# A change to a kernel

A Trainium2 kernel in raw Bass. Each change is traced through the code before it is run; then its result is given, and at the end why.

## The inputs

From the reference program:

~~~python
D_MODEL = 1024
BATCH = 1
SEQ = 512
DEPTH = 2
BLOCK = 128
A_HEADS = 8
A_HEAD_DIM = 64
A_WIDTH = A_HEADS * A_HEAD_DIM
DILATED = ((128, 1), (512, 4), (2048, 16))
B_WIDTH = D_MODEL - A_WIDTH
SCONV_WIDTH = 3
IN_SPLITS = (A_WIDTH, A_WIDTH, A_WIDTH, B_WIDTH, B_WIDTH, B_WIDTH)
IN_WIDTH = sum(IN_SPLITS)
RET_HEADS = 4
RET_KDIM = D_MODEL // RET_HEADS
RET_VDIM = 2 * D_MODEL // RET_HEADS
RET_CHUNK = 128
ROPE_BASE = 10000.0
D_FF = 2816
FFN_CONV_WIDTH = 3
EPS = 1e-6
N_EVEN = (DEPTH + 1) // 2
N_ODD = DEPTH // 2
HEAD_DIM = 64
NSA_HEADS = 8
NSA_KV_HEADS = 2
NSA_GROUP = NSA_HEADS // NSA_KV_HEADS
SB_HEADS = 8
CMP_BLOCK = 32
CMP_STRIDE = 16
SLC_BLOCK = 64
SLC_TOPK = 16
WINDOW = 512
WIN_QBLOCK = 128
SLC_QCHUNK = 64
SB_QBLOCK = 128
CONV_WIDTH = 3
ROPE_THETA = 10000.0
RMS_EPS = 1e-6
NEG_INF = -1e30
FORCE_BONUS = 1e4
NSA_WIDTH = NSA_HEADS * HEAD_DIM
KV_WIDTH = NSA_KV_HEADS * HEAD_DIM
SB_WIDTH = SB_HEADS * HEAD_DIM
IN_WIDTH_2 = sum(IN_SPLITS_2)
def setup_inputs(seed=0):
    out = dict(first_inputs(seed))
    for name, value in second_inputs(seed + 1).items():
        if name != "x":
            out[name + "_2"] = value
    return out
def setup_inputs(seed=0):
    import zlib
    import numpy as np
    out = dict(_drawn_inputs(seed))
    spreads = {}
    factors = {'even_q_gain': 8.0,
     'even_k_gain': 8.0,
     'ret_gn_gain': 5.057,
     'g_pre_mix_2': 2.805,
     'ck_pe_2': 8.0,
     'ck_b1_2': 26.536,
     'cv_pe_2': 8.0,
     'cv_b1_2': 35.29,
     'g_post_mix_2': 3.507,
     'g_pre_ffn_2': 3.097,
     'conv_b_2': 5.909,
     'g_post_ffn_2': 4.352}
    for name, (base, spread) in spreads.items():
        noise = np.random.default_rng([zlib.crc32(name.encode()), seed]).standard_normal(out[name].shape)
        drawn = base * np.exp(spread * noise) if base else spread * noise
        out[name] = jnp.asarray(drawn.astype(out[name].dtype))
    for name, factor in factors.items():
        out[name] = (out[name] * factor).astype(out[name].dtype)
    return out
~~~

## The kernel

This version passes the check below. Parts that the changes do not touch are left out, as marked.

~~~python
import math
from collections import namedtuple
from contextlib import ExitStack
import numpy as np
import concourse.bass as bass
from concourse import mybir
F32 = mybir.dt.float32
F32R = mybir.dt.float32r
I32 = mybir.dt.int32
ALU = mybir.AluOpType
ACT = mybir.ActivationFunctionType
AX = mybir.AxisListType
S = 512
NQ = 4
DT = 8
FT = 22
EPS = 1e-6
NEG = -1e30
RING = 4
# ... lines 20 to 32 left out
for _name, _n in (("ident", 128), ("ones", 128), ("tri", 128), ("neg", 128), ("rot", 128), ("blk", 2), ("mhalf", 64),
                  ("causal", 512), ("cadd", 124), ("c01", 124), ("invf", 1)):
    CST[_name] = _at
    _at += _n
# ... lines 37 to 42 stand in the diff
    def tell(self, *events, by=1):
        self.count += by
        for event in events:
            assert self.at.setdefault(event, self.count) == self.count, event
        return self.handle
class Queue:
    def __init__(self, engine):
        self.engine, self.seen = engine, {}
    def wait_ge(self, flag, event):
        if self.engine is None:
            return
        v = flag.at[event]
        if self.seen.get(id(flag), 0) < v:
            self.seen[id(flag)] = v
            self.engine.wait_ge(flag.handle, v)
# ... lines 58 to 85 left out
def weights(D):
# ... lines 87 to 94 left out
    def ffn(f):
        u = W.stationary(D[f"w_up{f}"], 0, [("up", f, "g")], 40)
        W.stationary(D[f"w_up{f}"], u, [("up", f, i) for i in range(5, 2 * FT)], DT)
        W.stationary(D[f"w_down{f}"], 0, [("down", f, j) for j in range(DT)], FT)
# ... lines 99 to 123 left out
class Kit:
# ... lines 125 to 135 left out
    def xh(self, j):
        return self.XH[:, j * S:(j + 1) * S]
    def xl(self, j):
        return self.XL[:, j * S:(j + 1) * S]
    def x(self, j):
        return self.X[:, j * S:(j + 1) * S]
    def tmp(self, i):
        return self.TMP[:, i * S:(i + 1) * S]
# ... lines 144 to 154 left out
    def cs(self, name, n=128):
        return self.C[:, CST[name]:CST[name] + n]
    def vec(self, name, i=0):
        return self.VC[:, VEC[name] + i:VEC[name] + i + 1]
    def up(self, i):
# ... lines 160 to 164 left out
    def bank(self, event):
        return self.BK[self.place.get(event, 0)]
def bc(ap, dims):
    return bass.AP(ap.tensor, ap.offset, [list(ap.ap[0])] + [list(d) for d in dims])
def memory(nc, ctx):
    K = Kit()
    def sb(name, n, dt=F32):
        return ctx.enter_context(nc.sbuf_tensor(name, [128, n], dt))
    K.X = sb("x", DT * S)
    at = nc.sbuf_base
    K.XH = sb("xh", DT * S, F32R)
    K.XM = nc.alloc_sbuf_tensor_at("xm", [128, DT * S], F32, offset=at)
    K.XL = sb("xl", DT * S, F32R)
    K.RB = sb("ring", RING * UNIT)
    K.WH = sb("wh", SPLIT * HALF, F32R)
    K.WL = sb("wl", SPLIT * HALF, F32R)
    at = nc.sbuf_base
    K.BIG = sb("big", 22528)
    K.BIGR = nc.alloc_sbuf_tensor_at("bigr", [128, 22528], F32R, offset=at)
    at = nc.sbuf_base
    K.PP = sb("pp", 10 * S)
    PPR = nc.alloc_sbuf_tensor_at("ppr", [128, 10 * S], F32R, offset=at)
    at = nc.sbuf_base
    K.TMP = sb("tmp", 5 * S)
    K.TMPR = nc.alloc_sbuf_tensor_at("tmpr", [128, 5 * S], F32R, offset=at)
    K.ROPE = sb("rope", 2 * S)
    K.RSB = sb("rs", S)
    K.C = sb("cst", NCST)
    K.SM = sb("sm", 256)
    K.VC = sb("vec", NVEC)
    K.BK = [ctx.enter_context(nc.psum_tensor(f"bank{i}", [128, 512], F32)) for i in range(8)]
    K.F = Flags(*[Flag(ctx.enter_context(nc.semaphore(f"s_{name}"))) for name in FLAGS])
    K.place = {}
    B, BR, PP = K.BIG, K.BIGR, K.PP
    K.Q = [K.big(j * S) for j in range(8)]
    K.VT = B[:, 4096:6144]
    K.BT = [K.big(6144 + j * S) for j in range(4)]
    K.DIL, K.RT = K.big(20640), K.bigr(21152)
    K.HL = PPR[:, 2048:2240]
    K.POSI = PP[:, 0:S].bitcast(I32)
    K.GA = [K.big(j * S) for j in range(16)]
    K.OA = [K.big(8192 + j * S) for j in range(16)]
    K.RQ = [K.big(16384 + j * S) for j in range(4)]
    K.RV = B[:, 18432:20480]
    K.WT = [K.big(20480 + j * S) for j in range(4)]
    K.cosr, K.sinr = PP[:, 2048:2560], PP[:, 2560:3072]
    K.NQT = [K.big(j * S) for j in range(4)]
    K.KSL, K.KWN, K.KC, K.VCB = K.big(2048), K.big(2560), K.big(3072, 544), K.big(3616, 544)
    K.kcr, K.vcr = (t.rearrange("p (n r) -> p n r", r=16) for t in (K.KC, K.VCB))
    K.TM = K.big(4160, 1120)
    K.tmq = K.TM.rearrange("p (q n) -> p q n", q=NQ)
    K.SBQ = [K.big(5280 + j * S) for j in range(4)]
    K.SBK = [K.big(7328 + j * S) for j in range(4)]
    K.SBV, K.CS = K.big(9376, 2048), K.big(19616, 1024)
    K.GM = [K.big(11424 + j * S) for j in range(16)]
    K.ropes = [K.KC[:, 16:528], *K.NQT, K.KSL, K.KWN]
    K.hid, K.gates = K.big(20640, 128), K.big(20896, 96)
    K.gv = K.gates.rearrange("p (q n) -> p q n", q=NQ)
    K.kcc, K.vcc = K.big(20992, 64), B[0:64, 21056:21184]
    off = {3: 0, 2: 128, 1: 384, 0: 768}
    K.SPB = [K.big(2048 + off[0]), K.big(3328 + off[0]), K.big(20640 + off[0]), K.CS[:, 0:512]]
    K.SPH = [{kt: K.bigr(o + off[kt], S - 128 * kt) for kt in (1, 2, 3)} for o in (2048, 3328, 20640)]
    K.SPH.append({1: K.bigr(20128, 384), 2: K.bigr(4608, 256), 3: K.bigr(20512, 128)})
    K.SPL = [{kt: K.TMPR[:, o + off[kt]:o + off[kt] + S - 128 * kt] for kt in (1, 2, 3)} for o in (0, 768, 1536)]
    K.SPL.append({1: K.bigr(21920, 384), 2: K.TMPR[:, 2304:2560], 3: K.bigr(22304, 128)})
    K.TN = K.bigr(4864, 256)
# ... lines 231 to 247 left out
        for m, parts in enumerate((((3, 1, 0),), ((3, 2, 0),), ((2, 1, 0), (0, 1, 384)), ((2, 2, 0), (0, 2, 384)),
                                   ((1, 1, 0), (1, 2, 256)))):
# ... lines 250 to 268 left out
GAIN = {("e",): ("even_norm", 0), ("f", 0): ("ffn_norm", 0), ("r",): ("odd_norm", 0), ("f", 1): ("ffn_norm", 8),
# ... lines 270 to 281 left out
def build(nc, D, out):
    with ExitStack() as ctx:
        K = memory(nc, ctx)
        K.D, K.out, K.W = D, out, weights(D)
# ... lines 286 to 291 left out
        def _(e):
            sync_program(e, Queue(e), K)
        @block.scalar
        def _(e):
            scalar_program(e, Queue(e), K)
        @block.vector
        def _(e):
            vector_program(e, Queue(e), K)
        @block.gpsimd
        def _(e):
            gpsimd_program(e, Queue(e), K)
        @block.tensor
        def _(e):
            tensor_program(e, Queue(e), K)
def sync_program(e, q, K):
    F, W = K.F, K.W
    e.dma_start(K.x(0), K.D["x"][:, 0:S]).then_inc(F.x0.tell("x", by=16), 16)
    for u, (src, width, pieces) in enumerate(W.units):
        if u >= RING:
            before = W.units[u - RING][2]
# ... lines 312 to 334 left out
def tensor_program(e, q, K):
    F, W, BK = K.F, K.W, K.BK
    vacated = {}
    at = [-1, 0]
    turn = [[5, 6, 7], 0]
    def empty(b):
        for flag, event in vacated.get(b, ()):
            q.wait_ge(flag, event)
    def next_bank():
        b = turn[0][turn[1] % len(turn[0])]
        turn[1] += 1
        return b
    def take():
        if at[1] == 0:
            at[0] += 1
        p, c = at[0], at[1]
        at[1] = (at[1] + 1) % 4
        return p, c
    def high(o, p, c, oh, start):
        if c == 0:
            q.wait_ge(F.hi, ("piece", p))
        e.matmul(o, K.wh(p, c * 128, 128), oh, start=start, stop=False, skip_group_check=True)
        if c == 0:
            q.wait_ge(F.lo, ("piece", p))
        e.matmul(o, K.wl(p, c * 128, 128), oh, start=False, stop=False, skip_group_check=True)
    def low(o, p, c, ol, stop, *events):
        m = e.matmul(o, K.wh(p, c * 128, 128), ol, start=False, stop=stop, skip_group_check=True)
        if c == 3:
            events += (("piece", p),)
        if events:
            m.then_inc(F.proj.tell(*events), 1)
    def xn(s):
        def oh(k):
            q.wait_ge(F.act, ("xh", s, k))
            return K.xh(k)
        def ol(k):
            q.wait_ge(F.dve, ("xl", s, k))
            return K.xl(k)
        return oh, ol
    def steps(key, nk, operand, freed, b=None, hooks={}):
        b = next_bank() if b is None else b
        K.place[key] = b
        for k in range(nk):
            oh = operand[0](k)
            if k == 0:
                empty(b)
            p, c = take()
            high(BK[b][:, :], p, c, oh, k == 0)
            low(BK[b][:, :], p, c, operand[1](k), k == nk - 1, *([("tile", *key)] if k == nk - 1 else []))
            if k in hooks:
                hooks[k]()
            if k < nk - 1:
                yield
        vacated[b] = [(freed, ("freed", *key))]
        yield
# ... lines 390 to 398 stand in the diff
                    K.place[(*key, m)] = b
                    vacated[b] = [(F.dve, ("freed", *key, m))]
                parts.append(take())
                high(BK[b][:, :], *parts[m], oh, k == 0)
            ol = operand[1](k)
            for m, b in enumerate(banks):
                low(BK[b][:, :], *parts[m], ol, k == nk - 1, *([("tile", *key, m)] if k == nk - 1 else []))
            if k in hooks:
                hooks[k]()
    def by_token(key, n, s, flag, hooks={}):
        for k in range(DT):
# ... lines 410 to 412 left out
            q.wait_ge(F.act, ("xh", s, k))
            q.wait_ge(F.dve, ("xl", s, k))
            for i in range(NQ):
# ... lines 416 to 425 left out
                events = [("tile", *key, i)] if k == DT - 1 else []
                if i == NQ - 1:
                    events.append(("piece", p))
                if events:
                    m.then_inc(F.proj.tell(*events), 1)
            if k in hooks:
                hooks[k]()
    def sums(s, slot, b=2, apart=None):
        q.wait_ge(F.pool if s in POOLED else F.dve, ("sq", s))
        q.wait_ge(F.cst, "cst")
        empty(b)
        vacated[b] = [(F.dve, ("ms", s))]
        for i in range(NQ):
            m = e.matmul(BK[b][:, i:i + 1], K.tmp(slot)[:, i * 128:(i + 1) * 128], K.cs("ones", 1), start=i == 0,
                         stop=apart is None and i == NQ - 1, skip_group_check=True)
        if apart is not None:
            q.wait_ge(F.act, ("sq", s, DT - 1))
            for i in range(NQ):
                m = e.matmul(BK[b][:, i:i + 1], K.tmp(apart)[:, i * 128:(i + 1) * 128], K.cs("ones", 1), start=False,
                             stop=i == NQ - 1, skip_group_check=True)
        m.then_inc(F.stat.tell(("sums", s)), 1)
    def spread(s, at, b, freed, event):
        q.wait_ge(F.pool, ("rsn", s))
        empty(b)
        vacated[b] = [(freed, event)]
        for i in range(NQ):
            m = e.matmul(BK[b][:, i * 128:(i + 1) * 128], bc(K.SM[:, at + i:at + i + 1], [[0, 128]]), K.cs("ident"),
                         start=True, stop=True, skip_group_check=True)
        m.then_inc(F.stat.tell(("spread", s)), 1)
    def norm(s, first=1, second=3):
        return {first: lambda: sums(s, (DT - 1) % 3), second: lambda: spread(s, 224, 3, F.act, ("rs", s))}
    def square_sums(j):
        q.wait_ge(F.act, ("qksq", j))
        for i in range(NQ):
            m = e.matmul(BK[4][:, 16 * i + 2 * j:16 * i + 2 * j + 2], K.tmp(j % 5)[:, i * 128:(i + 1) * 128],
                         K.cs("blk", 2), start=j == 0 and i == 0, stop=j == 7, skip_group_check=True)
        m.then_inc(F.stat.tell(("qksq", j)), 1)
    def fills(gens):
        gens = list(gens)
        def fill(n):
            while n > 0 and gens:
                try:
                    next(gens[0])
                    n -= 1
# ... lines 470 to 476 stand in the diff
            if t < n:
                if steps[t].early is not None:
                    cmp_turn(L[1], steps[t].early)
                for pair in steps[t].pairs:
                    for i, u in enumerate(pair):
# ... lines 482 to 486 left out
                        m = e.matmul(BK[i][:, u.at:u.at + w], u.q[r, u.qt * 128:w], u.k[r, 0:w], start=True, stop=True,
                                     skip_group_check=True)
# ... lines 489 to 493 left out
            if 0 <= t - 2 < n:
                for i in range(2):
                    q.wait_ge(F.dve, ("p", L, t - 2, i))
                    empty(2 + i)
                    for pair in steps[t - 2].pairs:
                        u = pair[i]
                        for c in range(u.at, u.at + (u.qt + 1) * 128, 128):
                            m = e.transpose(BK[2 + i][:, c:c + 128], K.pr(2 * (t - 2) + i)[:, c:c + 128], K.cs("ident"))
                    m.then_inc(F.attn.tell(("turned", L, t - 2, i)), 1)
                    vacated[2 + i] = [(F.act, ("pt", L, t - 2, i))]
# ... lines 504 to 510 stand in the diff
                    e.matmul(BK[4][:, :], K.vcc, K.cp(step.cmp)[0:64, :], start=True, stop=False,
                             skip_group_check=True).then_inc(F.attn.tell(("cmpv", L[1], step.cmp)), 1)
                q.wait_ge(F.act, step.pairs[0][0].vready)
                for pair in step.pairs:
                    for kt in range(pair[0].qt + 1):
                        for i, u in enumerate(pair):
                            q.wait_ge(F.act, ("pt", L, t - 3, i))
                            c = u.at + kt * 128
                            m = e.matmul(BK[4][u.base:u.base + 64, u.qt * 128:(u.qt + 1) * 128], u.v(kt),
                                         K.pt(2 * (t - 3) + i)[:, c:c + 128], start=u.start and kt == 0,
# ... lines 521 to 527 stand in the diff
        q.wait_ge(F.dve, ("cmp", l))
        empty(b)
        for i in range(NQ):
            c0 = (4 * j + i) * 64
            m = e.transpose(BK[b][0:64, i * 128:(i + 1) * 128], K.CS[:, c0:c0 + 64], K.cs("ident"))
        m.then_inc(F.attn.tell(("ct", l, j)), 1)
        vacated[b] = [(F.act, ("ct", l, j))]
# ... lines 535 to 548 left out
    m.then_inc(F.attn.tell("qkrow"), 1)
    fill = fills(steps(("ec", i), DT, xn(s), F.dve) for i in range(12))
    fill(8)
    q.wait_ge(F.act, "qkrow")
    for n, j in enumerate((0, 4, 1, 5, 2, 6, 3, 7)):
        b = n % 4
        empty(b)
        p, c = take()
# ... lines 557 to 559 left out
        m = e.matmul(BK[b][:, :], K.wh(p, c * 128, 128), K.RT, start=True, stop=True)
        if c == 3:
            m.then_inc(F.proj.tell(("piece", p), ("sel", j)), 1)
# ... lines 563 to 572 stand in the diff
    def mixed_low(k):
        q.wait_ge(F.dve, ("ol", "e", k))
        return K.bigr(12288 + k * S)
# ... lines 576 to 578 left out
    def hidden(f):
        def oh(k):
            q.wait_ge(F.act, ("hh", f, k))
            return K.bigr(k * S)
        def ol(k):
            q.wait_ge(F.dve, ("hl", f, k))
            return K.bigr((FT + k) * S)
        return oh, ol
# ... lines 587 to 600 stand in the diff
        for part in range(2):
            tile(("rqk", h, 2 * which + part), DT, xn(s), F.dve)
    def ret_stats(h):
        sums(("rh", h), 4, b=4)
    def ret_spread(h):
        spread(("rh", h), 64, 4, F.dve, ("of", h, 3))
    last = [turn[0][(turn[1] - 1 - i) % 6] for i in range(6)]
    group(("r", "g"), DT, xn(s), sorted((4, 5, 6, 7), key=lambda b: -last.index(b)), norm(s))
    turn[0] = [5, 6, 7]
    by_token(("rv", 0), 512, s, F.act)
    for h in range(4):
        for kt in range(NQ):
            w = S - kt * 128
            empty(kt)
            for part in range(2):
                for which in range(2):
                    q.wait_ge(F.pool, ("rot", h, which, part))
                m = e.matmul(BK[kt][:, 0:w], K.RQ[2 + part][:, kt * 128:(kt + 1) * 128], K.RQ[part][:, kt * 128:S],
                             start=part == 0, stop=part == 1)
            m.then_inc(F.attn.tell(("rs", h, kt)), 1)
# ... lines 621 to 638 left out
    def gated(k):
        q.wait_ge(F.act, ("oh", k))
        return K.bigr(k * S)
    def gated_low(k):
        q.wait_ge(F.dve, ("ol", k))
# ... lines 644 to 649 left out
    ffn(1, False)
    for l in range(2):
        s = ("n", l)
        def rotated(r):
            b = 2 + (r + 1) % 2
            q.wait_ge(F.dve, ("ra", l, r))
            empty(b)
# ... lines 657 to 663 stand in the diff
        tile(("n", l, 6), DT, xn(s), F.dve)
        rotated(2)
        rotated(3)
        tile(("n", l, 7), DT, xn(s), F.dve)
        rotated(4)
        turn[0] = [5, 6, 7]
        for i in range(2):
# ... lines 671 to 673 left out
            else:
                q.wait_ge(F.dve, ("freed", "n", l, "g", 1))
            q.wait_ge(F.dve, ("pe", l))
            empty(i)
            for part in range(2):
                u = W.raws["w1", l, 2 * i + part]
                q.wait_ge(K.landed(u), ("unit", u))
                for n in range(16):
                    for kv in range(2):
                        r = slice(64 * kv, 64 * kv + 64)
                        m = e.matmul(BK[i][r, 32 * part:32 * part + 32], K.slot(u)[r, n * 64:(n + 1) * 64],
                                     c[r, 2 * part:2 * part + 32, n], start=part == 0 and n == 0, stop=n == 15,
                                     skip_group_check=True)
                m.then_inc(F.attn.tell(("cmp", l, i, part), ("unit", u)), 1)
# ... lines 688 to 691 left out
        def compressed():
            w2 = K.VC[:, VEC["w2"] + 128 * l:VEC["w2"] + 128 * l + 128]
            for kv in range(2):
# ... lines 695 to 698 left out
                e.matmul(BK[4][r, 0:31], w2[r, 0:64], K.hid[r, 64:95], start=True, stop=True,
                         skip_group_check=True).then_inc(F.attn.tell(("kc", l, kv)), 1)
                q.wait_ge(F.act, ("gel", l, 1))
                empty(5 + kv)
                e.matmul(BK[5 + kv][32 * kv:32 * kv + 31, 0:64], K.hid[r, 96:127], w2[r, 64:128], start=True, stop=True,
                         skip_group_check=True).then_inc(F.attn.tell(("vc", l, kv)), 1)
# ... lines 705 to 707 left out
        q.wait_ge(F.act, ("kcc", l))
        for g in range(4):
# ... lines 710 to 713 left out
            for i in range(NQ):
                c0 = (g % 2 * 4 + i) * 64
                m = e.matmul(BK[b][:, c0:c0 + 64], K.NQT[g][:, i * 128:(i + 1) * 128], K.kcc, start=True, stop=True,
                             skip_group_check=True)
            if g % 2:
                m.then_inc(F.attn.tell(("cmps", l, b)), 1)
                vacated[b] = [(F.dve, ("cs", l, b))]
        for j in range(8):
# ... lines 722 to 728 stand in the diff
            r, b = slice(64 * kv, 64 * kv + 64), n % 4
            q.wait_ge(F.dve, ("freed", "sb", l, 4 + j))
            empty(b)
            e.matmul(BK[b][:, 0:S - kt * 128], K.SBK[j][r, kt * 128:(kt + 1) * 128], K.SBQ[j][r, kt * 128:S], start=True,
                     stop=True, skip_group_check=True).then_inc(F.attn.tell(("z", l, n)), 1)
        def sb_acc(n):
# ... lines 735 to 745 left out
            for k2 in range(kt + 1, 4):
                w2 = S - k2 * 128
                e.matmul(BK[b][:, w - w2:w], K.TN[:, 128:256], K.SPH[m][k2], start=False, stop=False, skip_group_check=True)
                i = e.matmul(BK[b][:, w - w2:w], K.TN[:, 128:256], K.SPL[m][k2], start=False, stop=True,
                             skip_group_check=True)
            i.then_inc(F.attn.tell(("acc", l, n)), 1)
            vacated[b] = [(F.act, ("w", l, n))]
        def sb_pv(n):
            j, kt, kv = n // 8, 3 - n % 8 // 2, n % 2
            h, base = 2 * j + kv, 64 * kv
# ... lines 756 to 767 stand in the diff
                sb_z(2 * t + 1)
            fill(2)
            if 0 <= t - 1 < 16:
                sb_acc(2 * t - 2)
                sb_acc(2 * t - 1)
            fill(2)
            if 0 <= t - 2 < 16:
# ... lines 775 to 781 stand in the diff
        def merged_low(k):
            q.wait_ge(F.dve, ("yl", l, k))
            return K.bigr((8 + k) * S)
        both = xn(("y", l))
# ... lines 786 to 793 left out
def scalar_program(e, q, K):
    F, W, BK = K.F, K.W, K.BK
    nxt = [0]
    def hi_to(p):
        while nxt[0] <= min(p, len(W.pieces) - 1):
# ... lines 799 to 807 left out
            e.activation(K.wh(i, 0, w), K.raw(i), ACT.Copy, bias=0.0, scale=1.0).then_inc(F.hi.tell(("piece", i)), 1)
    def hi_for(key):
        hi_to(W.ahead(key))
    def prescale(s, j):
        e.activation(K.xh(j), K.x(j), ACT.Copy, bias=0.0, scale=K.vec(GAIN[s][0], GAIN[s][1] + j)).then_inc(
            F.act.tell(("xh", s, j)), 1)
    def square(s, j, src):
        e.activation(K.tmp(j % 3), src, ACT.Square, bias=0.0, scale=1.0).then_inc(F.act.tell(("sq", s, j)), 1)
    def rs_row(s):
        q.wait_ge(F.stat, ("spread", s))
        e.activation(K.RSB[:, :], BK[3][:, :], ACT.Copy, bias=0.0, scale=1.0).then_inc(F.act.tell(("rs", s)), 1)
    def group(key, n, feed, hooks={}, nk=DT, ahead=3):
        for k in range(ahead):
            feed(k)
        for k in range(nk):
            if ahead == 3:
                hi_to(W.first[key] + ((k + 1) * n - 1) // 4 + 3)
            if k + ahead < DT:
                feed(k + ahead)
            hi_to(W.first[key] + ((k + 1) * n - 1) // 4 + 3)
            if k in hooks:
                hooks[k]()
    def nothing(j):
# ... lines 831 to 836 left out
    def by_token(key, n, dst, s, accum=None, hooks={}):
# ... lines 838 to 910 left out
    def qk_high():
        q.wait_ge(F.pool, "qkrs")
        q.wait_ge(F.dve, "qkzero")
        e.activation(bc(K.HL, [[48, 4], [1, 16]]), bc(K.SM[:, 64:128], [[16, 4], [1, 16]]), ACT.Copy, bias=0.0,
                     scale=1.0).then_inc(F.act.tell("qkhigh"), 1)
# ... lines 916 to 947 left out
    def ffn(f, late, feed):
# ... lines 949 to 998 left out
    def ret_square(h):
        for m in range(4):
            q.wait_ge(F.dve, ("oa", h, m))
            e.activation(K.tmp(1 + m), K.OA[4 * h + m], ACT.Square, bias=0.0, scale=1.0).then_inc(F.act.tell(("rsq", h, m)), 1)
    def ret_out(h, m):
        q.wait_ge(F.dve, ("og", h, m))
        e.activation(K.bigr((4 * h + m) * S), K.tmp(m), ACT.Copy, bias=0.0, scale=1.0).then_inc(
# ... lines 1006 to 1008 left out
    for h in range(4):
        for m in range(4):
            hi_for(("rg", h, m))
            q.wait_ge(F.dve, ("freed", "rg", h, m))
            e.activation(K.GA[4 * h + m], K.GA[4 * h + m], ACT.Silu, bias=0.0, scale=1.0).then_inc(
# ... lines 1014 to 1019 left out
    group(("ro", "g"), 3, nothing, {5 + m: lambda m=m: ret_out(3, m) for m in range(4)}, 16)
    residual(("ro",), ("f", 1))
    ffn(1, False, nothing)
    residual(("down", 1), ("n", 0))
    def post(s, key):
        for j in range(DT):
            hi_for((*key, j))
            q.wait_ge(F.proj, ("tile", *key, j))
# ... lines 1028 to 1044 stand in the diff
        for i in range(5, 8):
            hi_for(("n", l, i))
        for i in range(2):
            q.wait_ge(F.attn, ("cmp", l, i, 1))
            e.activation(K.hb(i), BK[i][:, 0:64], ACT.Copy, bias=0.0, scale=1.0).then_inc(F.act.tell(("hb", l, i)), 1)
# ... lines 1050 to 1052 left out
            e.activation(K.hid[:, 64 + 32 * i:95 + 32 * i], K.hid[:, 32 * i:32 * i + 31], ACT.Gelu_apprx_tanh,
                         bias=K.SM[:, 160 + i:161 + i], scale=1.0).then_inc(F.act.tell(("gel", l, i)), 1)
        def compressed():
            for kv in range(2):
# ... lines 1057 to 1059 left out
                e.activation(K.vcc[r, 64 * kv:64 * kv + 64], BK[5 + kv][r, 0:64], ACT.Copy, bias=0.0,
                             scale=1.0).then_inc(F.act.tell(("vcc", l, kv), *([("vcc", l)] if kv else [])), 1)
            q.wait_ge(F.dve, ("zero", l))
            e.activation(K.kcc[0:64, 0:31], BK[4][0:64, 0:31], ACT.Copy, bias=0.0, scale=1.0).then_inc(
                F.act.tell(("kc0", l)), 1)
            e.activation(K.kcc[64:128, 32:63], BK[4][64:128, 0:31], ACT.Copy, bias=0.0, scale=1.0).then_inc(
# ... lines 1066 to 1068 left out
        q.wait_ge(F.act, ("freed", "tm", l, 3))
        e.activation(K.gv, K.tmq[:, :, 256:280], ACT.Exp, bias=0.0, scale=-1.0).then_inc(F.act.tell(("gexp", l)), 1)
        q.wait_ge(F.dve, ("csub", l))
        c2d = bc(K.CS, [[32, 32], [1, 31]])
        e.activation(c2d, c2d, ACT.Exp, bias=0.0, scale=1.0).then_inc(F.act.tell(("cexp", l)), 1)
# ... lines 1074 to 1082 left out
        for t in range(18):
            pair = (2 * t, 2 * t + 1)
            kt = 3 - t % 4
            if t < 16:
                if t and (t - 1) % 4 < 3:
                    for n in (2 * t - 2, 2 * t - 1):
# ... lines 1089 to 1092 left out
                        e.activation(K.SPH[m % 4][kt1], K.pr(n)[:, 0:S - kt1 * 128], ACT.Copy, bias=0.0, scale=1.0).then_inc(
                            F.act.tell(("sph", l, n)), 1)
                for n in pair:
                    a = K.pr(n)[:, 0:S - kt * 128]
                    q.wait_ge(F.dve, ("zmin", l, n))
                    e.activation(a, a, ACT.Exp, bias=0.0, scale=1.0).then_inc(F.act.tell(("zexp", l, n)), 1)
                for n in pair:
                    a = K.pr(n)[:, 0:S - kt * 128]
                    q.wait_ge(F.act, ("zexp", l, n))
                    e.activation(a, a, ACT.Ln, bias=K.cs("ones", 1), scale=1.0).then_inc(F.act.tell(("zln", l, n)), 1)
            merge_to(fill_nsa(22) + 4 * (t + 1))
            if 0 <= t - 1 < 16:
                for n in (2 * t - 2, 2 * t - 1):
# ... lines 1106 to 1109 left out
                    e.activation(K.pt(n)[:, 0:w], BK[n % 4][:, 0:w], ACT.Exp, bias=0.0, scale=1.0).then_inc(
# ... lines 1111 to 1114 left out
            if 0 <= t - 2 < 16 and (t - 2) % 4 == 3:
                j = (t - 2) // 4
                q.wait_ge(F.attn, ("pv", l, 2 * t - 3))
                e.activation(K.SBQ[j], BK[4][:, :], ACT.Copy, bias=0.0, scale=1.0).then_inc(F.act.tell(("os", l, j)), 1)
        split(("y", l), [(K.SBQ[j], F.act, ("os", l, j)) for j in range(4)], 4)
        for m in range(DT):
            for i in range(2):
                q.wait_ge(F.dve, ("freed", "gm", l, m + 8 * i))
                e.activation(K.GM[m + 8 * i], K.GM[m + 8 * i], ACT.Sigmoid, bias=0.0, scale=1.0).then_inc(
                    F.act.tell(("sig", l, m + 8 * i)), 1)
            hi_for(("y", l, 2 * m + 1))
# ... lines 1126 to 1133 stand in the diff
    def lo_to(p):
        while nxt[0] <= min(p, len(W.pieces) - 1):
            i = nxt[0]
            nxt[0] += 1
# ... lines 1138 to 1143 left out
    def prescale(s, j):
        q.wait_ge(F.act, ("xh", s, j))
        e.scalar_tensor_tensor(out=K.xl(j), in0=K.x(j), scalar=K.vec(GAIN[s][0], GAIN[s][1] + j),
                               in1=K.xh(j).bitcast(F32), op0=ALU.mult, op1=ALU.subtract).then_inc(
            F.dve.tell(("xl", s, j)), 1)
    def add_squares(s, j, final):
        q.wait_ge(F.act, ("sq", s, j))
        if j > 1:
            q.wait_ge(F.dve, ("sqa", s, j - 1))
        e.tensor_tensor(K.tmp(j % 3), K.tmp(j % 3), K.tmp((j - 1) % 3), ALU.add).then_inc(
            F.dve.tell(("sqa", s, j), *([("sq", s)] if j == final else [])), 1)
    def mean_square(s, n, b=2, width=NQ):
        q.wait_ge(F.stat, ("sums", s))
        e.tensor_scalar(K.SM[:, 0:width], BK[b][:, 0:width], 1.0 / n, EPS, ALU.mult, ALU.add).then_inc(
            F.dve.tell(("ms", s)), 1)
    def group(key, n, feed, hooks={}, nk=DT, ahead=3):
        for k in range(ahead):
            feed(k)
        for k in range(nk):
            if k + ahead < DT:
                feed(k + ahead)
            lo_to(W.first[key] + ((k + 1) * n - 1) // 4 + 3)
            if k in hooks:
                hooks[k]()
    def nothing(j):
        pass
    def norm(s):
        return {1: lambda: mean_square(s, DT * 128)}
# ... lines 1172 to 1177 left out
        e.tensor_tensor(dst, K.bank(key)[:, :], K.RSB[:, :], ALU.mult).then_inc(F.dve.tell(("freed", *key), *events), 1)
    def by_token(key, hooks={}):
# ... lines 1180 to 1226 left out
        key = ("e", "g", j) if j < 3 else ("e", j)
# ... lines 1228 to 1275 left out
    def sconv(f):
        j, part = f // 3, f % 3
        c, t = K.tmp(2 * j % 4), K.tmp((2 * j + 1) % 4)
        w = [K.vec("sconv", 3 * j + n) for n in range(3)]
        key = ("ec", f)
# ... lines 1281 to 1287 left out
            e.tensor_tensor(c, c, K.bank(key)[:, :], ALU.mult).then_inc(F.dve.tell(("freed", *key)), 1)
# ... lines 1289 to 1301 left out
            e.tensor_tensor(K.BT[j], t, K.bank(key)[:, :], ALU.mult).then_inc(F.dve.tell(("freed", *key), ("bt", j)), 1)
    done = [0]
# ... lines 1304 to 1336 left out
    def ffn(f, late, feed):
# ... lines 1338 to 1402 left out
    def rotate(h, which):
        keys = [("r", "g", 2 * which + i) if h == 0 else ("rqk", h, 2 * which + i) for i in range(2)]
        for i in range(2):
            q.wait_ge(F.proj, ("tile", *keys[i]))
        if h or which:
            q.wait_ge(F.pool, ("rot", h if which else h - 1, 1 - which, 1))
        if h and which == 0:
# ... lines 1410 to 1420 stand in the diff
            e.tensor_scalar(K.SM[:, 148 + i:149 + i], K.SM[:, 144 + i:145 + i], -1.0 / 512, None, ALU.mult).then_inc(
                F.dve.tell(("mean", h, i)), 1)
            v = K.RV[:, i * S:(i + 1) * S]
            q.wait_ge(F.dve, ("mean", h, i))
            e.tensor_scalar(v, v, K.SM[:, 148 + i:149 + i], None, ALU.add).then_inc(F.dve.tell(("rvc", h, i)), 1)
    def ret_out(h, m):
        n = 4 * h + m
        if m == 0:
            q.wait_ge(F.stat, ("spread", ("rh", h)))
# ... lines 1430 to 1435 left out
        e.tensor_tensor(K.tmp(m), K.tmp(m), K.GA[n], ALU.mult).then_inc(F.dve.tell(("og", h, m)), 1)
    def ret_low(h, m):
        n = 4 * h + m
        q.wait_ge(F.act, ("oh", n))
        e.tensor_tensor(K.bigr(8192 + n * S), K.tmp(m), K.bigr(n * S).bitcast(F32), ALU.subtract).then_inc(
# ... lines 1441 to 1448 left out
    q.wait_ge(F.act, ("rs", s))
    e.tensor_tensor(K.cosr, K.cosr, K.RSB[:, :], ALU.mult).then_inc(F.dve.tell("cosr"), 1)
    e.tensor_tensor(K.sinr, K.sinr, K.RSB[:, :], ALU.mult).then_inc(F.dve.tell("sinr"), 1)
    q.wait_ge(F.dve, "sinr")
    by_token(("rv", 0), {0: lambda: rotate(0, 0), 1: lambda: rotate(0, 1)})
    centre(0)
    for h in range(4):
# ... lines 1456 to 1466 left out
        for m in range(4):
            q.wait_ge(F.act, ("rsq", h, m))
            if m:
                if m > 1:
                    q.wait_ge(F.dve, ("rsa", h, m - 1))
                e.tensor_tensor(K.tmp(1 + m), K.tmp(1 + m), K.tmp(m), ALU.add).then_inc(
# ... lines 1473 to 1485 left out
    ffn(1, False, nothing)
    residual(("down", 1), ("n", 0))
    XM = [K.XM[:, j * S:(j + 1) * S] for j in range(DT)]
    def post(s, key, M):
        for j in range(DT):
            lo_for((*key, j))
            if 0 < j < DT - 1:
                add_squares(s, j, DT - 2)
# ... lines 1494 to 1509 stand in the diff
                prescale(nxt, j)
        return feed
    for l in range(2):
        s = ("n", l)
        q.wait_ge(F.proj, ("tile", "down", 1 + l, DT - 1))
# ... lines 1515 to 1519 left out
        def rope(r):
            q.wait_ge(F.attn, ("rot", l, r))
            e.tensor_tensor(K.tmp(2 * r % 4 + 1), BK[2 + (r + 1) % 2][:, :], K.ROPE[:, S:2 * S], ALU.mult).then_inc(
# ... lines 1523 to 1525 left out
            e.tensor_tensor(K.ropes[r], K.tmp(2 * r % 4), K.tmp(2 * r % 4 + 1), ALU.add).then_inc(
# ... lines 1527 to 1648 left out
        for m in range(DT):
            lo_for(("y", l, 2 * m))
            for i in range(2):
# ... lines 1652 to 1656 left out
                e.tensor_tensor(g, g, K.bank(key)[:, :], ALU.mult).then_inc(F.dve.tell(("freed", *key)), 1)
            q.wait_ge(F.dve, ("freed", "y", l, 2 * m + 1))
            e.tensor_tensor(K.GM[m], K.GM[m], K.GM[m + 8], ALU.add).then_inc(F.dve.tell(("yab", l, m)), 1)
            q.wait_ge(F.act, ("yh", l, m))
            e.tensor_tensor(K.bigr((8 + m) * S), K.GM[m], K.bigr(m * S).bitcast(F32), ALU.subtract).then_inc(
                F.dve.tell(("yl", l, m)), 1)
        M = K.GM[8:16]
        post(("p", l, "m"), ("wo", l), M)
# ... lines 1665 to 1675 stand in the diff
    q.wait_ge(F.dve, ("m", s, 7))
    e.tensor_tensor(K.x(7), K.x(7), XM[7], ALU.add).then_inc(F.dve.tell(("x", "end", 7)), 1)
def gpsimd_program(e, q, K):
    F = K.F
    def root(s, at, width=NQ):
        q.wait_ge(F.dve, ("ms", s))
# ... lines 1682 to 1687 stand in the diff
    e.tensor_tensor(K.SM[:, 64:128], K.SM[:, 0:64], K.cs("mhalf", 64), ALU.pow).then_inc(F.pool.tell("qkrs"), 1)
    root(("f", 0), 224)
    def rotate(h, which):
        for i, op in ((0, ALU.subtract), (1, ALU.add)):
            q.wait_ge(F.dve, ("rt", h, which, 2 * i + 1))
            if h:
                q.wait_ge(F.attn, ("rs", h - 1, 3))
            e.tensor_tensor(K.RQ[2 * which + i], K.tmp(2 * i), K.tmp(2 * i + 1), op).then_inc(
# ... lines 1696 to 1705 left out
    def add_squares(s, j):
        if j:
            q.wait_ge(F.act, ("sq", s, j))
            if j > 1:
                q.wait_ge(F.pool, ("sqa", s, j - 1))
            e.tensor_tensor(K.tmp(j % 3), K.tmp(j % 3), K.tmp((j - 1) % 3), ALU.add).then_inc(
                F.pool.tell(("sqa", s, j), *([("sq", s)] if j == DT - 1 else [])), 1)
    for l in range(2):
        s = ("n", l)
        def rope(r):
            q.wait_ge(F.dve, ("ra", l, r))
            q.wait_ge(F.attn, ("rot", l, r))
            e.tensor_tensor(K.tmp(2 * r % 4), K.tmp(2 * r % 4), K.ROPE[:, 0:S], ALU.mult).then_inc(
# ... lines 1719 to 1725 left out
        for t in range(18):
# ... lines 1727 to 1733 left out
            if 0 <= t - 1 < 16:
                for n in (2 * t - 2, 2 * t - 1):
                    a = K.pt(n)[:, 0:128]
# ... lines 1737 to 1747 stand in the diff
def constants():
    p = np.arange(128)
    c = np.zeros((128, NCST), np.float32)
# ... lines 1751 to 1753 left out
    put("ident", np.eye(128))
    put("ones", np.ones((128, 128)))
# ... lines 1756 to 1810 left out
def kernel(**inputs):
# ... lines 1812 to 1846 left out
    parts = [wq[:, 0:256], wk[:, 0:256]]
# ... lines 1848 to 1887 left out
~~~

## The check

Each version is built for the chip and then run in the instruction-level simulator with its race detector on. The run must end, and the outputs must be finite and agree with the reference within bounds. A version can fail by a data race, a semaphore race, a deadlock, NaN or inf, wrong values, a read of memory that it has not written, or a refusal by the build. The simulator fills memory that was never written with NaN and refuses most reads of bytes that still belong to an earlier tile.

## Change 1, to the kernel above

~~~diff
--- before.py
+++ after.py
@@ -37,6 +37,8 @@
 NCST = _at
 FLAGS = ("proj", "stat", "attn", "hi", "act", "lo", "dve", "pool", "land0", "land1", "land2", "land3",
          "x0", "first", "x1", "x2", "x3", "x4", "gain", "cst", "vec", "pos", "dil", "ret", "out")
+def half(ap, a):
+    return ap[:, a * S // 2:(a + 1) * S // 2]
 class Flag:
     def __init__(self, handle):
         self.handle, self.count, self.at = handle, 0, {}
@@ -390,9 +392,25 @@
     def tile(key, nk, operand, freed, hooks={}):
         for _ in steps(key, nk, operand, freed, None, hooks):
             pass
-    def group(key, nk, operand, banks, hooks):
+    def group(key, nk, operand, banks, hooks, border=False):
         for k in range(nk):
-            oh, parts = operand[0](k), []
+            parts = []
+            if border and k == 0:
+                s = ("f", key[1]) if key[0] == "up" else key[:2]
+                for a in range(2):
+                    q.wait_ge(F.act, ("xh", s, 0, a))
+                    for m, b in enumerate(banks):
+                        if a == 0:
+                            empty(b)
+                            K.place[(*key, m)] = b
+                            vacated[b] = [(F.dve, ("freed", *key, m))]
+                            parts.append(take())
+                        high(half(BK[b], a), *parts[m], half(K.xh(0), a), True)
+                ol = operand[1](k)
+                for m, b in enumerate(banks):
+                    low(BK[b][:, :], *parts[m], ol, False)
+                continue
+            oh = operand[0](k)
             for m, b in enumerate(banks):
                 if k == 0:
                     empty(b)
@@ -470,7 +488,7 @@
                 except StopIteration:
                     gens.pop(0)
         return fill
-    half = [None]
+    held = [None]
     def soft(L, steps, fill, upto):
         n = len(steps)
         for t in range(n + 3):
@@ -504,7 +522,7 @@
             fill(each // 2)
             if 0 <= t - 3 < n:
                 step = steps[t - 3]
-                q.wait_ge(F.act, half[0])
+                q.wait_ge(F.act, held[0])
                 if step.cmp is not None:
                     q.wait_ge(F.act, ("ct", L[1], step.cmp))
                     q.wait_ge(F.act, ("vcc", L[1]))
@@ -521,7 +539,7 @@
                                          stop=u.stop and kt == u.qt, skip_group_check=True)
                 m.then_inc(F.attn.tell(("values", L, t - 3)), 1)
                 if step.done is not None:
-                    half[0] = step.done
+                    held[0] = step.done
     def cmp_turn(l, j):
         b = next_bank()
         K.place["ct", l, j] = b
@@ -563,10 +581,10 @@
         else:
             m.then_inc(F.proj.tell(("sel", j)), 1)
         vacated[b] = [(F.dve, ("qk", j))]
-    half[0] = "qkrow"
+    held[0] = "qkrow"
     vacated[4] = []
     soft(("e", 0), even_steps(K), fill, fill_even)
-    vacated[4] = [(F.act, half[0])]
+    vacated[4] = [(F.act, held[0])]
     def mixed(k):
         q.wait_ge(F.act, ("oh", "e", k))
         return K.bigr(8192 + k * S)
@@ -587,14 +605,32 @@
     def ffn(f, late):
         s = ("f", f)
         turn[0] = [0, 1, 4, 5, 6, 7]
-        group(("up", f, "g"), DT, xn(s), [next_bank() for _ in range(5)], {} if late else norm(s))
+        group(("up", f, "g"), DT, xn(s), [next_bank() for _ in range(5)], {} if late else norm(s), late)
         for i in range(5, 2 * FT):
             tile(("up", f, i), DT, xn(s), F.dve, norm(s, 0, 2) if late and i == 5 else {})
         for j in range(DT):
             tile(("down", f, j), FT, hidden(f), F.dve)
     def post(s):
-        sums(s, 6 % 3, apart=7 % 3)
-        spread(s, 64, 3, F.dve, ("added", s))
+        q.wait_ge(F.dve, ("sq", s))
+        empty(2)
+        empty(3)
+        for i in range(NQ):
+            e.matmul(BK[2 + i // 2][:, i:i + 1], K.tmp(6 % 3)[:, i * 128:(i + 1) * 128], K.cs("ones", 1), start=i % 2 == 0,
+                     stop=False, skip_group_check=True)
+        q.wait_ge(F.act, ("sq", s, DT - 1))
+        for i in range(NQ):
+            m = e.matmul(BK[2 + i // 2][:, i:i + 1], K.tmp(7 % 3)[:, i * 128:(i + 1) * 128], K.cs("ones", 1), start=False,
+                         stop=i % 2 == 1, skip_group_check=True)
+            if i % 2:
+                m.then_inc(F.stat.tell(("sums", s, i // 2)), 1)
+        for i in range(NQ):
+            if i % 2 == 0:
+                q.wait_ge(F.pool, ("rsn", s, i // 2))
+            m = e.matmul(BK[2 + i // 2][:, i * 128:(i + 1) * 128], bc(K.SM[:, 64 + i:65 + i], [[0, 128]]), K.cs("ident"),
+                         start=True, stop=True, skip_group_check=True)
+            if i % 2:
+                m.then_inc(F.stat.tell(("spread", s, i // 2)), 1)
+        vacated[2] = vacated[3] = [(F.act, ("rs", s))]
     ffn(0, False)
     s = ("r",)
     def ret_qk(h, which):
@@ -657,7 +693,7 @@
             e.matmul(BK[b][:, :], K.cs("rot"), K.tmp(2 * r % 4), start=True, stop=True).then_inc(F.attn.tell(("rot", l, r)), 1)
             vacated[b] = [(F.dve, ("rb", l, r))]
         turn[0] = [0, 1, 4, 5, 6, 7]
-        group(("n", l, "g"), DT, xn(s), [next_bank() for _ in range(5)], {} if l else norm(s))
+        group(("n", l, "g"), DT, xn(s), [next_bank() for _ in range(5)], {} if l else norm(s), l == 1)
         tile(("n", l, 5), DT, xn(s), F.dve, norm(s, 0, 4) if l else {})
         rotated(0)
         rotated(1)
@@ -722,7 +758,7 @@
             tile(("sb", l, j), DT, xn(s), F.dve)
         by_token(("sbv", l), 512, s, F.act)
         fill = fills(steps(("gm", l, j), DT, xn(s), F.dve) for j in range(16))
-        half[0] = ("kcc", l)
+        held[0] = ("kcc", l)
         soft(("n", l), nsa_steps(K, l), fill, fill_nsa)
         def sb_z(n):
             j, kt, kv = n // 8, 3 - n % 8 // 2, n % 2
@@ -756,12 +792,12 @@
             q.wait_ge(F.pool, ("w", l, n))
             q.wait_ge(F.act, ("freed", "sbv", l, 3))
             if kt == 3:
-                q.wait_ge(F.act, half[0])
+                q.wait_ge(F.act, held[0])
             e.matmul(BK[4][base:base + 64, kt * 128:S], K.SBV[:, kt * S + h * 64:kt * S + (h + 1) * 64],
                      K.pt(n)[:, 0:S - kt * 128], start=kt == 3, stop=kt == 0,
                      skip_group_check=True).then_inc(F.attn.tell(("pv", l, n)), 1)
             if kt == 0 and kv == 1:
-                half[0] = ("os", l, j)
+                held[0] = ("os", l, j)
         for t in range(16 + 2):
             if t < 16:
                 sb_z(2 * t)
@@ -775,7 +811,7 @@
                 sb_pv(2 * t - 4)
                 sb_pv(2 * t - 3)
         fill(10 ** 6)
-        vacated[4] = [(F.act, half[0])]
+        vacated[4] = [(F.act, held[0])]
         def merged(k):
             q.wait_ge(F.act, ("yh", l, k))
             return K.bigr(k * S)
@@ -1028,17 +1064,30 @@
             if j >= 3:
                 q.wait_ge(F.dve, ("sqa", s, j - 2))
             square(s, j, K.bank((*key, j))[:, :])
-    def post_feed(s):
+    def half_row(s, a):
+        q.wait_ge(F.stat, ("spread", s, a))
+        e.activation(half(K.RSB, a), half(BK[2 + a], a), ACT.Copy, bias=0.0, scale=1.0).then_inc(
+            F.act.tell(("rsh", s, a), *([("rs", s)] if a else [])), 1)
+    def post_feed(s, before):
         def feed(j):
-            q.wait_ge(F.dve, ("x", s, j))
-            prescale(s, j)
+            if j == 0:
+                for a in range(2):
+                    half_row(before, a)
+                    q.wait_ge(F.dve, ("x", s, 0, a))
+                    e.activation(half(K.xh(0), a), half(K.x(0), a), ACT.Copy, bias=0.0,
+                                 scale=K.vec(GAIN[s][0], GAIN[s][1])).then_inc(
+                        F.act.tell(("xh", s, 0, a), *([("xh", s, 0)] if a else [])), 1)
+            else:
+                q.wait_ge(F.dve, ("x", s, j))
+                prescale(s, j)
             if j >= 3:
                 q.wait_ge(F.pool, ("sqa", s, j - 2))
             square(s, j, K.x(j))
         return feed
     for l in range(2):
         s = ("n", l)
-        group(("n", l, "g"), 5, post_feed(s) if l else nothing, {} if l else {3: lambda: rs_row(s)})
+        group(("n", l, "g"), 5, post_feed(s, ("p", 0, "f")) if l else nothing,
+              {} if l else {3: lambda: rs_row(s)})
         if l:
             hi_for(("n", l, 5))
             rs_row(s)
@@ -1126,8 +1175,10 @@
             q.wait_ge(F.dve, ("yab", l, m))
             e.activation(K.bigr(m * S), K.GM[m], ACT.Copy, bias=0.0, scale=1.0).then_inc(F.act.tell(("yh", l, m)), 1)
         post(("p", l, "m"), ("wo", l))
-        ffn(2 + l, True, post_feed(("f", 2 + l)))
+        ffn(2 + l, True, post_feed(("f", 2 + l), ("p", l, "m")))
         post(("p", l, "f"), ("down", 2 + l))
+    for a in range(2):
+        half_row(("p", 1, "f"), a)
 def vector_program(e, q, K):
     F, W, BK = K.F, K.W, K.BK
     nxt = [0]
@@ -1410,11 +1461,11 @@
             q.wait_ge(F.dve, ("rsa", h - 1, 3))
             if h > 1:
                 q.wait_ge(F.act, ("oh", 4 * h - 5))
-        for i, (half, c) in enumerate(((0, K.cosr), (1, K.sinr), (0, K.sinr), (1, K.cosr))):
+        for i, (part, c) in enumerate(((0, K.cosr), (1, K.sinr), (0, K.sinr), (1, K.cosr))):
             events = [("rt", h, which, i)]
             if i == 3:
                 events += [("freed", *key) for key in keys]
-            e.tensor_tensor(K.tmp(i), K.bank(keys[half])[:, :], c, ALU.mult).then_inc(F.dve.tell(*events), 1)
+            e.tensor_tensor(K.tmp(i), K.bank(keys[part])[:, :], c, ALU.mult).then_inc(F.dve.tell(*events), 1)
     def centre(h):
         for i in range(NQ):
             q.wait_ge(F.act, ("freed", "rv", h, i))
@@ -1494,16 +1545,29 @@
             q.wait_ge(F.act, ("sq", s, j))
             e.tensor_scalar(M[j], K.bank((*key, j))[:, :], 1.0, None, ALU.mult).then_inc(
                 F.dve.tell(("freed", *key, j)), 1)
-        mean_square(s, DT * 128)
+        for a in range(2):
+            q.wait_ge(F.stat, ("sums", s, a))
+            e.tensor_scalar(K.SM[:, 2 * a:2 * a + 2], BK[2 + a][:, 2 * a:2 * a + 2], 1.0 / (DT * 128), EPS, ALU.mult,
+                            ALU.add).then_inc(F.dve.tell(("ms", s, a)), 1)
+    def half_scale(s, key, M, gain, a):
+        q.wait_ge(F.stat, ("spread", s, a))
+        q.wait_ge(F.dve, ("freed", *key, DT - 1))
+        e.scalar_tensor_tensor(out=half(M[0], a), in0=half(M[0], a), scalar=gain, in1=half(BK[2 + a], a), op0=ALU.mult,
+                               op1=ALU.mult).then_inc(F.dve.tell(("m", s, 0, a), *([("m", s, 0)] if a else [])), 1)
     def post_feed(s, key, M, gain, gi, nxt):
         def feed(j):
-            q.wait_ge(F.stat, ("spread", s))
             if j == 0:
-                q.wait_ge(F.dve, ("freed", *key, DT - 1))
-            e.scalar_tensor_tensor(out=M[j], in0=M[j], scalar=K.vec(gain, gi + j), in1=BK[3][:, :], op0=ALU.mult,
-                                   op1=ALU.mult).then_inc(F.dve.tell(("m", s, j), *([("added", s)] if j == DT - 1 else [])), 1)
-            q.wait_ge(F.dve, ("m", s, j))
-            e.tensor_tensor(K.x(j), K.x(j), M[j], ALU.add).then_inc(F.dve.tell(("x", nxt, j)), 1)
+                for a in range(2):
+                    half_scale(s, key, M, K.vec(gain, gi), a)
+                    q.wait_ge(F.dve, ("m", s, 0, a))
+                    e.tensor_tensor(half(K.x(0), a), half(K.x(0), a), half(M[0], a), ALU.add).then_inc(
+                        F.dve.tell(("x", nxt, 0, a)), 1)
+            else:
+                q.wait_ge(F.act, ("rs", s))
+                e.scalar_tensor_tensor(out=M[j], in0=M[j], scalar=K.vec(gain, gi + j), in1=K.RSB[:, :], op0=ALU.mult,
+                                       op1=ALU.mult).then_inc(F.dve.tell(("m", s, j)), 1)
+                q.wait_ge(F.dve, ("m", s, j))
+                e.tensor_tensor(K.x(j), K.x(j), M[j], ALU.add).then_inc(F.dve.tell(("x", nxt, j)), 1)
             if j:
                 prescale(nxt, j - 1)
             if j == DT - 1:
@@ -1665,11 +1729,14 @@
         ffn(2 + l, True, post_feed(("p", l, "m"), ("wo", l), M, "g_post_mix_2", 8 * l, ("f", 2 + l)))
         post(("p", l, "f"), ("down", 2 + l), XM)
     s = ("p", 1, "f")
-    q.wait_ge(F.stat, ("spread", s))
-    q.wait_ge(F.dve, ("freed", "down", 3, DT - 1))
     for j in range(DT):
-        e.scalar_tensor_tensor(out=XM[j], in0=XM[j], scalar=K.vec("g_post_ffn_2", 8 + j), in1=BK[3][:, :], op0=ALU.mult,
-                               op1=ALU.mult).then_inc(F.dve.tell(("m", s, j)), 1)
+        if j == 0:
+            for a in range(2):
+                half_scale(s, ("down", 3), XM, K.vec("g_post_ffn_2", 8), a)
+        else:
+            q.wait_ge(F.act, ("rs", s))
+            e.scalar_tensor_tensor(out=XM[j], in0=XM[j], scalar=K.vec("g_post_ffn_2", 8 + j), in1=K.RSB[:, :], op0=ALU.mult,
+                                   op1=ALU.mult).then_inc(F.dve.tell(("m", s, j)), 1)
         if j % 2:
             q.wait_ge(F.dve, ("m", s, j - 1))
             e.tensor_tensor(K.x(j - 1), K.x(j - 1), XM[j - 1], ALU.add).then_inc(F.dve.tell(("x", "end", j - 1)), 1)
@@ -1682,6 +1749,11 @@
         q.wait_ge(F.cst, "cst")
         e.tensor_tensor(K.SM[:, at:at + width], K.SM[:, 0:width], K.cs("mhalf", width), ALU.pow).then_inc(
             F.pool.tell(("rsn", s)), 1)
+    def half_roots(s):
+        for a in range(2):
+            q.wait_ge(F.dve, ("ms", s, a))
+            e.tensor_tensor(K.SM[:, 64 + 2 * a:66 + 2 * a], K.SM[:, 2 * a:2 * a + 2], K.cs("mhalf", 2), ALU.pow).then_inc(
+                F.pool.tell(("rsn", s, a)), 1)
     s = ("e",)
     root(s, 224)
     q.wait_ge(F.dve, "qkms")
@@ -1737,11 +1809,11 @@
                     q.wait_ge(F.act, ("w", l, n))
                     e.affine_select(out=a, in_=a, pattern=[[1, 128]], compare_op=ALU.is_gt, fill=0.0, base=0,
                                     channel_multiplier=-1).then_inc(F.pool.tell(("w", l, n)), 1)
-        root(("p", l, "m"), 64)
+        half_roots(("p", l, "m"))
         for j in range(DT):
             add_squares(("f", 2 + l), j)
         root(("f", 2 + l), 224)
-        root(("p", l, "f"), 64)
+        half_roots(("p", l, "f"))
     for j in (1, 3, 5):
         q.wait_ge(F.dve, ("m", ("p", 1, "f"), j))
         e.tensor_tensor(K.x(j), K.x(j), K.XM[:, j * S:(j + 1) * S], ALU.add).then_inc(F.pool.tell(("x", "end", j)), 1)
~~~

### Trace

Step 1. Hunks in order.
- `half(ap, a)`: columns `a*256:(a+1)*256`.
- Tensor `group`: a `border` branch for k = 0, on the five banks of the group, in two column halves.
- `half` list renamed `held` (soft, sb_pv, vacated[4]).
- `ffn` and `("n", l, "g")`: pass `late` and `l == 1` as `border`.
- Tensor `post`: sums and spread split over banks 2 and 3, with events `("sums", s, a)`, `("rsn", s, a)`, `("spread", s, a)`.
- Scalar: `half_row` into RSB; `post_feed` makes `xh(0)` in halves; two `half_row` calls at the end.
- Vector: `rotate` renames a loop variable; `post` makes `ms` in halves; `half_scale`; feed j = 0 in halves, j ≥ 1 from RSB; the tail likewise.
- Gpsimd: `half_roots` replaces two `root` calls, SM[:, 64:68].

Step 2. The helper and renames. For a = 0 the slice is 0:256, for a = 1 it is 256:512. Operands are tensors or two-dimensional views, all 512 wide, so the slices are in bounds. The printed uses of the old list all read `held`; `rotate` uses `part`. The left-out lines cannot be checked for a leftover `half[0]`. Nothing printed is left over.

Step 3. Border group, waits. Keys: `("up", 2, "g")` gives s = ("f", 2); `("n", 1, "g")` gives ("n", 1). Scalar feed(0) tells `("xh", s, 0, a)` for a = 0 and 1, with `("xh", s, 0)` on a = 1. The tensor waits therefore have producers. For a = 0, m = 0..4, `parts.append(take())` yields c = 0,1,2,3,0. For a = 1 the same parts are reused before `low` reports the piece at c = 3, so the weights are still held. Skipping `hooks[0]` costs nothing, since hooks are `{}` when border is set.

Step 4. Border group, PSUM bits. The line is `high(half(BK[b], a), *parts[m], half(K.xh(0), a), True)`. Inside `high` the first matmul has `start=start`, the second `start=False`. Is a second start in one bank harmless? Bank b by hand:
- a = 0: the `wh` matmul with start clears the bank's bits, writes columns 0:256 and sets their bits; `wl` adds there. Columns 0:256 hold the high part.
- a = 1: the `wh` matmul with start=True writes columns 256:512. The Trainium skill's page on PSUM states that such a matmul clears the bits of the whole 2 KiB bank over the quadrants written, whichever bytes it writes. The output spans 128 partitions, so all four quadrants clear, columns 0:256 included. The data stays, its bits go. `wl` adds in 256:512.
- Then `low(BK[b][:, :], *parts[m], ol, False)` runs over all 512 columns with start=False. Columns 256:512 have bits set and add. Columns 0:256 have bits clear and overwrite.

So for tokens 0..255 the product of `xh(0)` with wh and wl is replaced by the small product of wh with `xl(0)`. From k = 1 on, the bits are set again and the rest adds. One eighth of the contraction is missing in half the tokens, for five output tiles.

Step 5. Does the kernel elsewhere confirm this reading of start? `sb_pv` writes `BK[4][base:base + 64, kt * 128:S]` with `start=kt == 3`. The start writes only columns 384:512; kt = 2 then writes 256:512 without start and must overwrite 256:384. That works only because the one start cleared the rest of the bank. `square_sums` likewise starts only at `j == 0 and i == 0`. Step 4 stands.

Step 6. Where it matters: `border` is true for `ffn(2)`, `ffn(3)` and `("n", 1, "g")`. The affected tiles are five up tiles in each FFN and five projections in layer 1. These errors are finite: the overwritten value is a product of valid operands. They flow into the FFN product and the output. The post-norm rescales but does not restore the missing terms.

Step 7. Tensor `post`. Sums: i = 0,1 go to bank 2, columns 0,1; i = 2,3 to bank 3, columns 2,3. `start=i % 2 == 0` starts each bank once; column 1 then meets a clear bit and overwrites. The `tmp(1)` round adds. `ms` reads `BK[2 + a][:, 2a:2a+2]`, matching. Spread of i = 0,1 into bank 2, columns 0:256, waits `("rsn", s, 0)`, which follows `("ms", s, 0)`, so the sums were read. Here the second start per bank is harmless, because each spread matmul is complete alone.

Step 8. Cycle check. PE issues both sums, then waits rsn 0, rsn 1. Gpsimd needs only ms a, vector needs sums a. Scalar runs half_row 0, waits `("x", s, 0, 0)`, then half_row 1. Vector feed(0) needs no scalar event; feed(1) waits `("rs", s)`, told by half_row 1. The chain ends. At the end scalar's two half_row calls feed the vector tail's `("rs", s)`.

Step 9. XM lies on XH. Scalar overwrites half a of `xh(0)` only after `("x", s, 0, a)`, the add that reads `half(M[0], a)`. That line orders it.

Step 10. Bank release. `vacated[2] = vacated[3] = [(F.act, ("rs", s))]` omits the vector read in `half_scale`. The next printed use is `sums` in bank 2 after `q.wait_ge(F.pool if s in POOLED else F.dve, ("sq", s))`; that event rests on squares of x, after the x(0) adds, so the vector read is over.

Step 11. Scalar `half_row` and vector `half_scale` both wait for `("spread", s, a)` and both read `half(BK[2 + a], a)`. Nothing orders the two reads. The PSUM page says overlapping reads by two engines in one bank and quadrant collide on the chip. Whether the simulator's detector reports two reads is not shown. This is a possible race, dependent on overlap.

Step 12. Weighing. The lost high product of step 4 happens on every schedule. The read pair of step 11 is possible, and would show as a race if reported. No build refusal or deadlock appears in the printed lines. The forecast is finite but wrong outputs, from the second `start=True` in the border branch.

Verdict before the run: it gives wrong values (chance of passing: 4 in 100).

### Result

The version failed with a data race.

~~~text
PsumBankConflict: PSUM bank conflict (core 0): DVE READ(bank2) and the earlier Activation READ(bank2) both use PSUM bank 2, partitions 0-31, and nothing orders them: the earlier instruction is Activation instruction #1284 and engine DVE is only synchronized with Activation instructions through #1283.
Prior Instruction I-5222 : ACT Activation wait:S[s_stat]>=29 out=[dt.float32@rs_set:[[512, 128], [1, 256]]] in=[dt.float32@bank2_set:[[512, 128], [1, 256]], 0, 1, 0] func=ActivationFunctionType.Copy  update:S[s_act]++1
Current Instruction I-10743 : DVE TensorScalarPtr wait:S[s_dve]>=1115 out=[dt.float32@big_set+15520:[[22528, 128], [1, 256]]] in=[dt.float32@big_set+15520:[[22528, 128], [1, 256]], dt.float32@vec_set+48:[[1130, 128], [1, 1]], dt.float32@bank2_set:[[512, 128], [1, 256]]] op0=AluOpType.mult reverse0=False op1=AluOpType.mult reverse1=False apply_transpose=False is_tensor_scalar_addr=False is_scalar_tensor_tensor=True is_tensor_tensor_scan=False negate_second_output=False  update:S[s_dve]++1
~~~

## Trying a fix

Step 11 names it: Activation I-5222 (#1284) is `half_row`, DVE I-10743 is `half_scale` on `M[0]`, both reading bank 2; DVE is synchronized only through #1283. DVE should read `RSB` after `("rsh", s, a)`. The second `start=True` of step 4 must become `a == 0`.

~~~diff
--- before.py
+++ after.py
@@ -406,5 +406,5 @@
                             vacated[b] = [(F.dve, ("freed", *key, m))]
                             parts.append(take())
-                        high(half(BK[b], a), *parts[m], half(K.xh(0), a), True)
+                        high(half(BK[b], a), *parts[m], half(K.xh(0), a), a == 0)
                 ol = operand[1](k)
                 for m, b in enumerate(banks):
@@ -1551,7 +1551,7 @@
                             ALU.add).then_inc(F.dve.tell(("ms", s, a)), 1)
     def half_scale(s, key, M, gain, a):
-        q.wait_ge(F.stat, ("spread", s, a))
+        q.wait_ge(F.act, ("rsh", s, a))
         q.wait_ge(F.dve, ("freed", *key, DT - 1))
-        e.scalar_tensor_tensor(out=half(M[0], a), in0=half(M[0], a), scalar=gain, in1=half(BK[2 + a], a), op0=ALU.mult,
+        e.scalar_tensor_tensor(out=half(M[0], a), in0=half(M[0], a), scalar=gain, in1=half(K.RSB, a), op0=ALU.mult,
                                op1=ALU.mult).then_inc(F.dve.tell(("m", s, 0, a), *([("m", s, 0)] if a else [])), 1)
     def post_feed(s, key, M, gain, gi, nxt):
~~~

Only Activation now reads the spread banks, and `("rs", s)` covers their release. The new wait adds no cycle: `half_row` 0 needs only the spread, and `half_row` 1 needs `("x", s, 0, 0)`, which follows `("rsh", s, 0)`. In the border branch one start per bank keeps the first half's bits and lets the second half overwrite cleared ones. The remaining risk is an ordering of `RSB` or a bank in left-out lines. Chance of passing: 86 in 100.

The patched version passed the check.

The pass confirms the two hunks together; `a == 0` was not tested alone, and the patched version was not run on a chip. The patch cures the read pair without excess order; the scale now starts after the copy. "Only Activation now reads the spread banks" holds for the spread rows alone: vector `post` still reads `BK[2 + a][:, 2 * a:2 * a + 2]`. The two closing `half_row` calls wait for no `("x", s, 0, 0)`.

## Why change 1 failed

The rule is on the Trainium skill's PSUM page: accesses by two engines to one bank and quadrant must be ordered, two reads included. Before the change vector alone read the spread row of `post`, in bank 3.

On a chip the missing order matters when the two reads overlap in time: that page measures ScalarE reads with VectorE reads raising `PSUM_COLLISION`, and colliding readers mostly getting wrong data.

The trace in hindsight. Step 11 held the cause. It went wrong in treating the report as doubtful ("not shown") and as dependent on overlap, and step 12 ranked it second. The PSUM page names ScalarE-read with VectorE-read as a collision, and the check runs a race detector. An order-based report needs no lucky overlap. The race is also met early, in the first `post`, before the `xh(0)` that the first border group consumes is made, while wrong values show only in a comparison after the run.

Step 4 described a second fault that follows from the page's rule on start. No run shows its values, as the first one stopped earlier. The patched version no longer has it. Step 10 is right that the vector read is over by the next printed use of bank 2, but that does not order the two reads.

To carry over. When a change makes a second engine access a PSUM bank in a quadrant that another engine also accesses, look for a wait, or a chain of waits, that orders the two accesses, even if both are reads. Rank a missing one above wrong values that only the final comparison would catch.
